# A change to a kernel

A Trainium2 kernel in raw Bass. Each change is traced through the code before it is run; then its result is given, and at the end why.

## The inputs

From the reference program:

~~~python
D_MODEL = 1024
BATCH = 1
SEQ = 256
DEPTH = 2
GRID_W = 64
CTX_LEN = 256
Q_BLOCK = 128
ROPE_THETA = 10000.0
EPS = 1e-6
MLA_HEADS = 4
MLA_Q_LORA = 256
MLA_KV_LORA = 128
MLA_NOPE = 64
MLA_ROPE = 32
MLA_V = 64
MLA_QK = MLA_NOPE + MLA_ROPE
MLA_IN = MLA_Q_LORA + MLA_KV_LORA + MLA_ROPE
GQA_Q_HEADS = 4
GQA_KV_HEADS = 2
GQA_GROUP = GQA_Q_HEADS // GQA_KV_HEADS
GQA_HEAD_DIM = 64
GQA_IN = (GQA_Q_HEADS + 2 * GQA_KV_HEADS) * GQA_HEAD_DIM
ML_HEADS = 4
ML_HEAD_DIM = 64
ML_WIDTH = ML_HEADS * ML_HEAD_DIM
ML_CHUNK = 64
ML_IN = 4 * ML_WIDTH + 4 * ML_HEADS
HY_WIDTH = 256
HY_ORDER = 2
HY_BANDS = 16
HY_FEAT = 1 + 2 * HY_BANDS
HY_HIDDEN = 64
HY_IN = (HY_ORDER + 1) * HY_WIDTH
HY_DECAY_TARGET = 1e-2
HY_SHORT_PCT = 0.3
HY_LONG_PCT = 1.5
N_BRANCH = 4
BRANCH_W = 256
GATE_IN = N_BRANCH * D_MODEL
IN_OFFSETS = (MLA_IN, MLA_IN + GQA_IN, MLA_IN + GQA_IN + ML_IN, MLA_IN + GQA_IN + ML_IN + HY_IN)
D_IN = MLA_IN + GQA_IN + ML_IN + HY_IN + GATE_IN
PEER_HEADS = 8
~~~

The reference program's inputs, by name, type and shape:

~~~text
x: float32 [1, 256, 1024]
c: float32 [1, 1024]
ctx: float32 [1, 256, 1024]
c_ctx: float32 [1024]
ada_w: float32 [2, 1024, 6144]
ada_b: float32 [2, 6144]
norm1: float32 [2, 1024]
norm2: float32 [2, 1024]
w_in: float32 [2, 1024, 6832]
mla_q_norm: float32 [2, 256]
mla_kv_norm: float32 [2, 128]
mla_w_uq: float32 [2, 256, 384]
mla_w_ukv: float32 [2, 128, 512]
mla_qk_norm_q: float32 [2, 96]
mla_qk_norm_k: float32 [2, 96]
gqa_qk_norm_q: float32 [2, 64]
gqa_qk_norm_k: float32 [2, 64]
ml_gate_b: float32 [2, 4, 4]
ml_norm: float32 [2, 4, 64]
hy_conv: float32 [2, 3, 768]
hy_w1: float32 [2, 33, 64]
hy_b1: float32 [2, 64]
hy_freq: float32 [2, 2, 64]
hy_w2: float32 [2, 64, 64]
hy_b2: float32 [2, 64]
hy_w3: float32 [2, 64, 1024]
hy_bias: float32 [2, 2, 256]
w_branch: float32 [2, 4, 256, 1024]
w_out: float32 [2, 1024, 1024]
peer_wq: float32 [2, 1024, 2048]
peer_subkeys: float32 [2, 8, 2, 128, 128]
peer_u: float32 [2, 16384, 1024]
peer_v: float32 [2, 16384, 1024]
~~~

## The kernel

This version passes the check below. Parts that the changes do not touch are left out, as marked.

~~~python
from contextlib import ExitStack, contextmanager
import concourse.bass as bass
from concourse import mybir
F32 = mybir.dt.float32
F32R = mybir.dt.float32r
U32 = mybir.dt.uint32
ALU = mybir.AluOpType
ACT = mybir.ActivationFunctionType
AX = mybir.AxisListType
P = 128
D = 1024
KD = D // P
CTX = 256
LAT = 256
TOK = CTX + LAT
NB = TOK // P
LAYERS = 2
EPS = 1e-6
BANK = 512
BANKS = 8
MLA_Q, MLA_KV, MLA_PE, MLA_NOPE, MLA_V, MLA_H = 256, 128, 32, 64, 64, 4
MLA_QK = MLA_NOPE + MLA_PE
GQA_Q, GQA_KV, HD = 4, 2, 64
ML_H = 4
ML_W = ML_H * HD
# ... lines 26 to 28 left out
O_HY = O_ML + 4 * ML_W + 4 * ML_H
O_GATE = O_HY + 3 * HY_W
# ... lines 31 to 36 stand in the diff
(C_ID, C_ONES, C_BONES, C_TRI_F, C_TRI_B, C_STR_F, C_STR_B, C_NEG_F, C_NEG_B, C_ROT_M, C_ROT_G, C_IOTA,
 C_N) = range(13)
NUMBER = [0, 0]
@contextmanager
def stage(nc, *names):
    NUMBER[0] += 1
    sems = [nc.alloc_semaphore(f"{n}_{NUMBER[0]}") for n in names]
    with nc.Block() as block:
        yield (block, *sems)
    nc.clear_and_free_semaphores(sems)
    nc.all_engine_barrier()
def sbuf(nc, name, shape, dtype):
    NUMBER[1] += 1
    return nc.sbuf_tensor(f"{name}_{NUMBER[1]}", shape, dtype)
class Chain:
    def __init__(self, eng, sem):
        self.eng, self.sem, self.n = eng, sem, 0
    def step(self, ins):
        self.n += 1
        ins.then_inc(self.sem, 1)
    def meet(self):
        self.eng.wait_ge(self.sem, self.n)
    def link(self, ins):
        self.step(ins)
        self.meet()
def split_matmul(nc, out, left, right, first, last):
    nc.tensor.matmul(out, left(0), right(0), start=first, stop=False)
    nc.tensor.matmul(out, left(0), right(1), start=False, stop=False)
    return nc.tensor.matmul(out, left(1), right(0), start=False, stop=last)
# ... lines 66 to 68 left out
def weight_ring(nc, width):
    ring = Mem()
    with ExitStack() as ctx:
        ring.raw = ctx.enter_context(sbuf(nc, "ring_raw", [P, 2, KD, width], F32))
        ring.split = [ctx.enter_context(sbuf(nc, f"ring_split{r}", [P, 2, KD, width], F32R)) for r in range(2)]
        yield ring
def columns(weights, bounds):
    w = weights.rearrange("(k p) n -> p k n", p=P)
    return [w[:, :, lo:hi] for lo, hi in zip(bounds, bounds[1:])]
def setup(nc, m, d):
    with ExitStack() as ctx:
        tok = ctx.enter_context(sbuf(nc, "tok", [P, NB, D], F32))
# ... lines 81 to 83 left out
        (block, consts_in, tok_in, c_in, tok_turned, c_turned, resid_by_act, c_exp, c_copied, dve_own, act_own) = (
            ctx.enter_context(stage(nc, "consts_in", "tok_in", "c_in", "tok_turned", "c_turned", "resid_by_act",
                                    "c_exp", "c_copied", "dve_own", "act_own")))
        @block.sync
        def _(sp):
            sp.dma_start(m.sq[:, :, :], d["k_square"].rearrange("(c p) n -> p c n", p=P)).then_inc(consts_in, 16)
            sp.dma_start(tok[:, 0:2, :], d["ctx"][0].rearrange("(b p) n -> p b n", p=P)).then_inc(tok_in, 16)
            sp.dma_start(tok[:, 2:4, :], d["x"][0].rearrange("(b p) n -> p b n", p=P)).then_inc(tok_in, 16)
            sp.dma_start(crow[0:KD, :], d["c"].rearrange("o (k p) -> (o k) p", p=P)).then_inc(c_in, 16)
            sp.dma_start(crow[KD:, :], d["c_ctx"].rearrange("(k p) -> k p", p=P)).then_inc(c_in, 16)
# ... lines 94 to 107 left out
        def _(act):
            act.wait_ge(c_turned, 1)
            act.wait_ge(c_copied, 1)
            nc.scalar.activation(cexp[:, :], craw[:, :], ACT.Exp, scale=-1.0).then_inc(c_exp, 1)
            for k in range(KD):
                act.wait_ge(tok_turned, k + 1)
                nc.scalar.copy(m.resid[:, k, :], m.ps[:, k % 4, :]).then_inc(resid_by_act, 1)
# ... lines 115 to 127 left out
MCH = 256
class SideModulation:
    def __init__(self, nc, m, weights, lo, hi, raw, row, banks, turned_bank, ins, passed, mult, out, turned):
        self.nc, self.m, self.lo, self.n = nc, m, lo, (hi - lo) // MCH
        self.weights = weights.rearrange("(k p) n -> p k n", p=P)
        self.raw, self.row, self.banks, self.turned_bank = raw, row, banks, turned_bank
        self.ins, self.passed, self.mult, self.out, self.turned = ins, passed, mult, out, turned
# ... lines 135 to 137 left out
        at = self.lo + j * MCH
# ... lines 139 to 150 left out
    def turn(self, pe, j):
        nc, m = self.nc, self.m
        pe.wait_ge(self.out, j + 1)
        for q in range(MCH // P):
            at = 2 * (j * (MCH // P) + q)
# ... lines 156 to 158 left out
    def copy(self, act, j):
        nc, m = self.nc, self.m
        act.wait_ge(self.mult, j + 1)
        if j >= 2:
            act.wait_ge(self.turned, j - 1)
        nc.scalar.copy(self.row[:, j % 2, :], m.ps[0:2, self.banks[j % 2], 0:MCH]).then_inc(self.out, 1)
# ... lines 165 to 168 left out
    for v, at in ((V_N1, KD), (V_N2, 4 * KD)):
# ... lines 170 to 193 left out
def modulation(nc, m, d):
    CH = 512
    NCH = 2 * D // CH
    RING = 3
    vecs = small_vectors(d, 0)
    with ExitStack() as ctx:
# ... lines 200 to 217 left out
        def _(act):
            act.wait_ge(zeroed, 1)
            for at, n, w, src, c0 in vecs[len(vecs) // 2:]:
                act.dma_start(vrow[at:at + n, c0:c0 + w], src).then_inc(vecs_in, 16)
            for c in range(NCH):
                act.wait_ge(chunk_mult, c + 1)
                nc.scalar.copy(mrow[:, c * CH:(c + 1) * CH], m.ps[0:2, c % 2, :]).then_inc(row_out, 1)
        @block.tensor
        def _(pe):
            def turn(c):
# ... lines 228 to 245 left out
            nc.tensor.transpose(m.ps[:, 6, 0:P], vrow[:, :], m.sq[:, C_ID, :]).then_inc(vecs_turned, 1)
        @block.vector
        def _(dve):
            own = Chain(dve, dve_own)
            nc.vector.memset(vrow[:, :], 0.0).then_inc(zeroed, 1)
            dve.wait_ge(vecs_turned, 1)
# ... lines 252 to 265 stand in the diff
        w_ins = (w_in0, w_in1)
        width = chunks[0].shape[2]
# ... lines 268 to 270 left out
        def _(sp):
            for c in range(2):
                sp.dma_start(raw[c], chunks[c]).then_inc(w_ins[c], 16)
        @block.scalar
        def _(act):
            for k in range(KD):
                if k >= 3:
                    act.wait_ge(summed, k - 2)
                nc.scalar.activation(sq[:, k % 3, t0:], m.resid[:, k, t0:], ACT.Square).then_inc(squared, 1)
            act.wait_ge(scaled, 1)
            nc.scalar.activation(rs[:, t0:], rs[:, t0:], ACT.Sqrt).then_inc(rooted, 1)
            for c in range(2):
                act.wait_ge(w_ins[c], 16)
# ... lines 284 to 297 stand in the diff
            for k in range(KD):
                pe.wait_ge(squared, k + 1)
                nc.tensor.matmul(m.ps[:, 0, 0:T], m.sq[:, C_ONES, :], sq[:, k % 3, t0:], start=(k == 0),
                                 stop=(k == KD - 1)).then_inc(summed, 1)
        @block.vector
        def _(dve):
            own = Chain(dve, dve_own)
            dve.wait_ge(summed, KD)
            nc.vector.tensor_scalar(rs[:, t0:], m.ps[:, 0, 0:T], 1.0 / D, EPS, ALU.mult, ALU.add).then_inc(scaled, 1)
            dve.wait_ge(rooted, 1)
            own.link(nc.vector.reciprocal(rs[:, t0:], rs[:, t0:]))
            for k in range(KD):
# ... lines 310 to 319 stand in the diff
CW = 272
def input_projection(nc, m, d, hs, t, l, q0, ring):
    wide = lambda dst: [(dst, slice(0, P))]
    chunks = [
# ... lines 324 to 339 left out
    groups = []
    for c, (_, _, fm, tm) in enumerate(chunks):
# ... lines 342 to 344 left out
    with ExitStack() as ctx:
        raw, w = ring.raw, ring.split
        gbias = ctx.enter_context(sbuf(nc, "gbias", [1, 16], F32))
        (block, heads_in, bias_in, group_mult, act_out, dve_out, w_rounded, w_rested, w_in0, w_in1) = ctx.enter_context(
            stage(nc, "heads_in", "bias_in", "group_mult", "act_out", "dve_out", "w_rounded", "w_rested", "w_in0", "w_in1"))
        w_ins = (w_in0, w_in1)
# ... lines 351 to 363 left out
        def _(pool):
            for c, (_, n, _, _) in list(enumerate(chunks))[1:]:
                if c >= 2:
                    pool.wait_ge(w_rounded, c - 1)
                nc.gpsimd.tensor_tensor(w[c % 2][:, 1, :, 0:n], raw[:, c % 2, :, 0:n],
                                        w[c % 2][:, 0, :, 0:n].bitcast(F32), ALU.subtract).then_inc(w_rested, 1)
        @block.tensor
        def _(pe):
            pe.wait_ge(bias_in, 16)
            seen = 0
            for i, (c, kind, grp, b) in enumerate(groups):
# ... lines 375 to 379 left out
                at = grp[0] - chunks[c][0]
# ... lines 381 to 396 left out
        def out_of(i):
            _, kind, grp, b = groups[i]
# ... lines 399 to 418 left out
        def _(dve):
            for i in range(1, len(groups), 2):
                dve.wait_ge(group_mult, i + 1)
                for dst, src in out_of(i):
                    ins = nc.vector.tensor_copy(dst, src)
                ins.then_inc(dve_out, 1)
# ... lines 425 to 428 left out
        sq = ctx.enter_context(sbuf(nc, "sq", [P, 3, TOK], F32))
        rs = ctx.enter_context(sbuf(nc, "rs", [P, 3, TOK], F32))
        xn = ctx.enter_context(sbuf(nc, "xn", [P, 2, TOK], F32))
# ... lines 432 to 444 left out
        sums = (0, 1, 4)
# ... lines 446 to 449 left out
        def _(sp):
            for i in range(len(tiles)):
                for j in share(i):
                    side.load(sp, j)
# ... lines 454 to 585 left out
def attention(nc, m, t, blocks):
    SC = {0: MLA_QK ** -0.5, 1: HD ** -0.5}
    units = []
    for h in range(4):
        half = 64 * (h % 2)
# ... lines 591 to 595 left out
        half, kv = 64 * (h % 2), h // 2
# ... lines 597 to 608 left out
        (block, scored, maxed, exped, normed, turned, turn_out, summed, y_out, dve_own) = ctx.enter_context(stage(
            nc, "scored", "maxed", "exped", "normed", "turned", "turn_out", "summed", "y_out", "dve_own"))
# ... lines 611 to 688 left out
ORDER = {0: (0, 1, 2, 3), 1: (1, 0, 3, 2)}
# ... lines 690 to 702 left out
        at = ctx.enter_context(sbuf(nc, "aT", [P, 2, TOK], F32))
        st = ctx.enter_context(sbuf(nc, "stat", [P, 6, N], F32))
        hh = ctx.enter_context(sbuf(nc, "h", [P, NB, ML_W], F32))
        h2 = ctx.enter_context(sbuf(nc, "h2", [P, NB, ML_W], F32))
# ... lines 707 to 721 left out
        def _(sp):
            sp.dma_start(t.feat[:, :], d["k_feat"]).then_inc(hy_in, 16)
            sp.dma_start(t.w1[:, :], d["hy_w1"][l]).then_inc(hy_in, 16)
            sp.dma_start(t.w2[:, :], d["hy_w2"][l]).then_inc(hy_in, 16)
            sp.dma_start(t.w3[:, :], d["hy_w3"][l]).then_inc(hy_in, 16)
            sp.dma_start(t.dec[:, :, :], d["k_decay"].rearrange("(a p) n -> p a n", p=P)).then_inc(hy_in, 16)
            sp.wait_ge(hy_in, 80)
# ... lines 729 to 950 left out
        sb = lambda name, shape: ctx.enter_context(sbuf(nc, name, shape, F32))
# ... lines 952 to 973 left out
        def _(pool):
            pool.wait_ge(wg_rounded, 1)
            nc.gpsimd.tensor_tensor(flat(ring.split[0][:, 1]), flat(ring.raw[:, 0]), flat(ring.split[0][:, 0]).bitcast(F32),
                                    ALU.subtract)
        @block.sync
        def _(sp):
            sp.dma_start(dft[:, :, :, :], d["k_dft"].rearrange("c (a p) n -> p c a n", p=P)).then_inc(k_in, 16)
            for c in range(2):
                load_gates(sp, d, l, ring, c, wg_ins)
            sp.wait_ge(wg_in1, 32)
# ... lines 984 to 1167 left out
def merge(nc, m, d, hs, t, l, t0, ring):
    T = TOK - t0
    halves = [(kind, lo, hi) for kind, lo, hi in ((1, 0, CTX), (0, CTX, TOK)) if lo >= t0]
    steps = GATE_STEPS
    PAIRS = len(steps) // 2
    with ExitStack() as ctx:
        raw, wg = ring.raw, [ring.split[0], ctx.enter_context(sbuf(nc, "wg_split1", [P, 2, KD, 2, P], F32R))]
        wb = ctx.enter_context(sbuf(nc, "w_branch", [P, 2, N_BRANCH * 2, P], F32))
        wo = ctx.enter_context(sbuf(nc, "w_out", [P, 2, KD, P], F32))
        acc = ctx.enter_context(sbuf(nc, "merged", [P, KD, TOK], F32))
# ... lines 1178 to 1203 left out
        def _(pool):
            for c in range(1, PAIRS):
                pool.wait_ge(rounded, c)
                flat = lambda x: x.rearrange("p k i n -> p (k i n)")
                nc.gpsimd.tensor_tensor(flat(wg[c % 2][:, 1]), flat(raw[:, c % 2]), flat(wg[c % 2][:, 0]).bitcast(F32),
                                        ALU.subtract).then_inc(rested, 1)
# ... lines 1210 to 1255 left out
        def _(dve):
            for n, (k, i) in enumerate(steps):
# ... lines 1258 to 1271 left out
                nc.vector.tensor_tensor(acc[:, k, t0:], acc[:, k, t0:], pr[:, n % 2, t0:], ALU.add).then_inc(acc_done, 1)
            for k in range(KD):
                dve.wait_ge(o_mult, k + 1)
                for kind, lo, hi in halves:
                    ins = nc.vector.scalar_tensor_tensor(
                        out=m.resid[:, k, lo:hi], in0=m.ps[:, 4 + k % 4, lo - t0:hi - t0],
# ... lines 1278 to 1284 stand in the diff
    with ExitStack() as ctx:
        sb = lambda name, shape, dt=F32: ctx.enter_context(sbuf(nc, name, shape, dt))
# ... lines 1287 to 1302 left out
        part = sb("part", [P, 2, nb, TOPK], U32)
        partf = sb("partf", [P, 2, nb, TOPK])
# ... lines 1305 to 1315 stand in the diff
        side = l + 1 < LAYERS and SideModulation(nc, m, d["ada_w"][l + 1], 0, 6 * D, m_raw, m_row, (6, 7), 2,
                                                 (m_in0, m_in1), 0, m_mult, m_out, m_turned)
# ... lines 1318 to 1321 left out
        def _(sp):
            def load_wq(c):
                if c >= 3:
                    sp.wait_ge(rested, c - 2)
# ... lines 1326 to 1355 left out
        def _(pe):
# ... lines 1357 to 1367 left out
            def scores(h):
                for c in range(2):
# ... lines 1370 to 1372 left out
                    for n in range(nb):
                        at = (tb0 + n) * P
# ... lines 1375 to 1379 left out
            for q in range(4):
# ... lines 1381 to 1384 left out
                ins.then_inc(sk_turned, 1)
            pe.wait_ge(sk_out, 4)
# ... lines 1387 to 1391 left out
                    side.multiply(pe, j)
            if side:
# ... lines 1394 to 1406 stand in the diff
                for c in range(2):
                    act.wait_ge(q_mult, 2 * h + c + 1)
                    if h >= 2:
                        act.wait_ge(s_mult, 2 * (h - 2) + c + 1)
                    nc.scalar.copy(qT[:, h % 2, c, t0:], m.ps[:, c, 0:T]).then_inc(q_out, 1)
                if h + 2 < PH:
                    act.wait_ge(wq_ins[h % 2], 16 * (h // 2 + 1))
                    act.wait_ge(q_mult, 2 * (h + 1))
                    nc.scalar.copy(wq[h % 2][:, 0], raw[:, h % 2]).then_inc(rounded, 1)
# ... lines 1416 to 1420 left out
            for h in range(PH):
                for c in range(2):
# ... lines 1423 to 1425 left out
                    nc.scalar.copy(sc[:, h % 2, c, :, :].rearrange("p a b -> p (a b)"), m.ps[:, 4 + c, 0:T]
                                   ).then_inc(s_out, 1)
# ... lines 1428 to 1431 left out
            if side:
                act.wait_ge(m_turned, side.n)
                nc.scalar.copy(m.products[:, :, :].rearrange("p j r -> p (j r)"), m.ps[:, 2, 0:12 * KD]
                               ).then_inc(products_out, 1)
                act.wait_ge(vecs_turned, 1)
# ... lines 1437 to 1447 stand in the diff
            def top16(rows, val, idx, src, src2):
                for r in rows:
# ... lines 1450 to 1461 left out
            def keys(h):
# ... lines 1463 to 1498 left out
            dve.wait_ge(g_exp, 1)
            if side:
                dve.wait_ge(products_out, 1)
                dve.wait_ge(vecs_out, 1)
                finish_modulation(nc, m, own, m.products, m.products[:, :, :].rearrange("p j r -> p (j r)"), 0, 6 * KD)
# ... lines 1504 to 1766 stand in the diff
        block, turned, copied, stored = ctx.enter_context(stage(nc, "turned", "copied", "stored"))
        @block.tensor
        def _(pe):
            for b in range(2):
                for k in range(KD):
                    ins = nc.tensor.transpose(m.ps[:, 2 * b + k // 4, (k % 4) * P:(k % 4 + 1) * P],
                                              m.resid[:, k, CTX + b * P:CTX + (b + 1) * P], m.sq[:, C_ID, :])
                    if k % 4 == 3:
                        ins.then_inc(turned, 1)
        @block.scalar
        def _(act):
            for i in range(4):
                act.wait_ge(turned, i + 1)
                nc.scalar.copy(tok[:, i // 2, (i % 2) * 512:(i % 2) * 512 + 512], m.ps[:, i, :]).then_inc(copied, 1)
        @block.sync
        def _(sp):
            sp.wait_ge(copied, 4)
            sp.dma_start(out[0].rearrange("(b p) n -> p b n", p=P), tok[:, :, :]).then_inc(stored, 16)
# ... lines 1785 to 1791 stand in the diff
        sb = lambda name, shape: ctx.enter_context(sbuf(nc, name, shape, F32))
        m.ps = ctx.enter_context(nc.psum_tensor("ps", [P, BANKS, BANK], F32))
        m.sq = sb("squares", [P, C_N, P])
        m.resid = sb("resid", [P, KD, TOK])
        m.cond = sb("cond", [P, KD, 2])
        m.vec = sb("vec", [P, V_ROWS])
        m.mod = sb("mod", [P, 6 * KD, 2])
# ... lines 1799 to 1801 left out
        for l in range(LAYERS):
            last = l == LAYERS - 1
            own0 = CTX if last else 0
            if l == 0:
                modulation(nc, m, d)
            with sbuf(nc, "h_split", [P, 2, KD, TOK], F32R) as hs:
                with ExitStack() as inner:
# ... lines 1809 to 1830 left out
                    ring = Mem()
                    ring.raw = inner.enter_context(sbuf(nc, "wg_raw", [P, 2, KD, 2, P], F32))
# ... lines 1833 to 1844 stand in the diff
        "mla_w_uq", "mla_w_ukv", "mla_qk_norm_q", "mla_qk_norm_k", "gqa_qk_norm_q", "gqa_qk_norm_k", "ml_gate_b",
        "ml_norm", "hy_conv", "hy_w1", "hy_b1", "hy_freq", "hy_w2", "hy_b2", "hy_w3", "hy_bias", "w_branch", "w_out",
        "peer_wq", "peer_subkeys", "peer_u", "peer_v"]
def _constants():
# ... lines 1849 to 1853 left out
    for name, base, half, n in (("m", MLA_NOPE, 8, 2), ("g", 0, 16, 4)):
        a = np.zeros((P, P), f)
        for s in range(n):
            for j in range(half):
                lo = base + s * 2 * half + j
# ... lines 1859 to 1868 left out
    for i, (base, half, reps) in enumerate(((MLA_NOPE, 8, 1), (0, 16, 2))):
        inv = (f(10000.0) ** (-np.arange(0, 2 * half, 2, dtype=f) / f(2 * half))).astype(f)
        for rep in range(reps):
            for ax in range(2):
                ang = (pos[ax].astype(f)[:, None] * inv).T
                for side in range(2):
                    at = base + rep * HD + ax * 2 * half + side * half
# ... lines 1876 to 1901 left out
~~~

## The check

Each version is built for the chip and then run in the instruction-level simulator with its race detector on. The run must end, and the outputs must be finite and agree with the reference within bounds. A version can fail by a data race, a semaphore race, a deadlock, NaN or inf, wrong values, a read of memory that it has not written, or a refusal by the build. The simulator fills memory that was never written with NaN and refuses most reads of bytes that still belong to an earlier tile. The race detector takes semaphore waits and drains, with what follows from them, as order. Queue order serves between TensorE's matmuls and transposes, except in the row-tile case below; on another engine it does not order a compute instruction's write after an earlier compute instruction's read, whatever the distance. It also counts as data races, when nothing orders them, two engines on one PSUM bank and 32-partition quadrant, reads included; two matmuls from different row tiles of one tiling mode into one bank and quadrant; and two Pool instructions in which different Q7 cores both read or both write the same 16 partitions, the cores being counted from each operand's start partition. A wait on an engine's compute instruction covers its earlier compute instructions. Most reads of SBUF or PSUM bytes last written under another tensor's name are refused, padding included.

## Change 1, to the kernel above

~~~diff
--- before.py
+++ after.py
@@ -31,6 +31,7 @@
 N_BRANCH = 4
 PH, NK, TOPK = 8, 128, 16
 HC = 2 * PH
+EXPERTS = NK * NK
 V_ADAB, V_N1, V_N2, V_CONV, V_HYB = 0, 48, 56, 64, 82
 V_MQ, V_MKV, V_MLN, V_QKQ, V_QKK, V_GQ, V_GK = 86, 88, 89, 91, 92, 93, 94
 V_B1, V_B2, V_FREQ, V_ROWS = 95, 96, 97, 99
@@ -252,14 +253,15 @@
             own.link(nc.vector.tensor_copy(m.vec[:, :], m.ps[:, 6, 0:V_ROWS]))
             dve.wait_ge(mods_turned, NCH)
             finish_modulation(nc, m, own, m.mod, m.ps[:, 7, 0:4 * KD], 0, 2 * KD)
-def mod_norm(nc, m, hs, at, t0, ring, chunks):
+def mod_norm(nc, m, hs, at, t0, ring, chunks, kept=None):
     T = TOK - t0
     halves = [(kind, lo, hi) for kind, lo, hi in ((1, 0, CTX), (0, CTX, TOK)) if lo >= t0]
     with ExitStack() as ctx:
         sq = ctx.enter_context(sbuf(nc, "sq", [P, 3, TOK], F32))
         rs = ctx.enter_context(sbuf(nc, "rs", [P, TOK], F32))
         xn = ctx.enter_context(sbuf(nc, "xn", [P, TOK], F32))
-        h = ctx.enter_context(sbuf(nc, "h", [P, 3, TOK], F32))
+        HB = KD if kept is not None else 3
+        h = kept if kept is not None else ctx.enter_context(sbuf(nc, "h", [P, HB, TOK], F32))
         (block, squared, summed, scaled, rooted, normed, rounded, rested, dve_own, w_in0, w_in1, w_rounded
          ) = ctx.enter_context(stage(nc, "squared", "summed", "scaled", "rooted", "normed", "rounded", "rested",
                                      "dve_own", "w_in0", "w_in1", "w_rounded"))
@@ -284,14 +286,14 @@
                 nc.scalar.copy(split[c][:, 0], raw[c]).then_inc(w_rounded, 1)
             for k in range(KD):
                 act.wait_ge(normed, k + 1)
-                nc.scalar.copy(hs[:, 0, k, t0:], h[:, k % 3, t0:]).then_inc(rounded, 1)
+                nc.scalar.copy(hs[:, 0, k, t0:], h[:, k % HB, t0:]).then_inc(rounded, 1)
         @block.gpsimd
         def _(pool):
             pool.wait_ge(w_rounded, 1)
             nc.gpsimd.tensor_tensor(split[0][:, 1], raw[0], split[0][:, 0].bitcast(F32), ALU.subtract)
             for k in range(KD):
                 pool.wait_ge(rounded, k + 1)
-                nc.gpsimd.tensor_tensor(hs[:, 1, k, t0:], h[:, k % 3, t0:], hs[:, 0, k, t0:].bitcast(F32),
+                nc.gpsimd.tensor_tensor(hs[:, 1, k, t0:], h[:, k % HB, t0:], hs[:, 0, k, t0:].bitcast(F32),
                                         ALU.subtract).then_inc(rested, 1)
         @block.tensor
         def _(pe):
@@ -310,10 +312,10 @@
                 if k >= 1:
                     dve.wait_ge(normed, k)
                 own.link(nc.vector.tensor_tensor(xn[:, t0:], m.resid[:, k, t0:], rs[:, t0:], ALU.mult))
-                if k >= 3:
-                    dve.wait_ge(rested, k - 2)
+                if k >= HB:
+                    dve.wait_ge(rested, k - HB + 1)
                 for kind, lo, hi in halves:
-                    ins = nc.vector.tensor_scalar(h[:, k % 3, lo:hi], xn[:, lo:hi],
+                    ins = nc.vector.tensor_scalar(h[:, k % HB, lo:hi], xn[:, lo:hi],
                                                   m.mod[:, at + KD + k, kind:kind + 1],
                                                   m.mod[:, at + k, kind:kind + 1], ALU.mult, ALU.add)
                 ins.then_inc(normed, 1)
@@ -1278,7 +1280,7 @@
                         scalar=m.mod[:, 2 * KD + k, kind:kind + 1], in1=m.resid[:, k, lo:hi], op0=ALU.mult, op1=ALU.add)
                 ins.then_inc(o_out, 1)
 QCH = 2 * P
-def peer_select(nc, m, d, hs, sel, l, t0, ring):
+def peer_select(nc, m, d, hs, chosen, share_of, l, t0, ring):
     T = TOK - t0
     tb0 = t0 // P
     nb = NB - tb0
@@ -1305,11 +1307,10 @@
         eq = sb("eq", [P, 2, nb, TOPK, TOPK])
         pick = sb("pick", [P, nb, 3, P])
         dn = sb("dn", [P, nb, PH])
-        (block, sk_in, sk_turned, sk_out, q_mult, q_out, s_mult, s_out, s_used, diffed, g_exp, picked, p_turned,
-         p_out, dve_own, rounded, rested, wq_in0, wq_in1, m_in0, m_in1, m_mult, m_out, m_turned,
+        (block, sk_in, sk_turned, sk_out, q_mult, q_out, s_mult, s_out, s_used, diffed, g_exp, dve_own, rounded, rested, wq_in0, wq_in1, m_in0, m_in1, m_mult, m_out, m_turned,
          zeroed, vecs_in, vecs_turned, vecs_out, products_out, placed, keyed) = ctx.enter_context(
              stage(nc, "sk_in", "sk_turned", "sk_out", "q_mult", "q_out", "s_mult", "s_out", "s_used", "diffed",
-                   "g_exp", "picked", "p_turned", "p_out", "dve_own", "rounded", "rested", "wq_in0", "wq_in1",
+                   "g_exp", "dve_own", "rounded", "rested", "wq_in0", "wq_in1",
                    "m_in0", "m_in1", "m_mult", "m_out", "m_turned", "zeroed", "vecs_in", "vecs_turned", "vecs_out",
                    "products_out", "placed", "keyed"))
         wq_ins = (wq_in0, wq_in1)
@@ -1394,13 +1395,6 @@
                 side.turn(pe, side.n - 1)
                 pe.wait_ge(vecs_in, 16 * len(vecs))
                 nc.tensor.transpose(m.ps[:, 3, 0:P], vrow[:, :], m.sq[:, C_ID, :]).then_inc(vecs_turned, 1)
-            pe.wait_ge(picked, 1)
-            for n in range(nb):
-                if n >= 2:
-                    pe.wait_ge(p_out, n - 1)
-                for i in range(3):
-                    ins = nc.tensor.transpose(m.ps[:, n % 2, i * P:(i + 1) * P], pick[:, n, i, :], m.sq[:, C_ID, :])
-                ins.then_inc(p_turned, 1)
         @block.scalar
         def _(act):
             def copy_queries(h):
@@ -1437,11 +1431,6 @@
                 nc.scalar.copy(m.vec[:, :], m.ps[:, 3, 0:V_ROWS]).then_inc(vecs_out, 1)
             act.wait_ge(diffed, PH)
             nc.scalar.activation(pick[:, :, 2, :], pick[:, :, 2, :], ACT.Exp).then_inc(g_exp, 1)
-            for n in range(nb):
-                act.wait_ge(p_turned, n + 1)
-                at = (tb0 + n) * P
-                nc.scalar.copy(sel[:, :, at:at + P], m.ps[:, n % 2, 0:3 * P].rearrange("p (a b) -> p a b", a=3)
-                               ).then_inc(p_out, 1)
         @block.vector
         def _(dve):
             own = Chain(dve, dve_own)
@@ -1504,263 +1493,165 @@
             weights = pick[:, :, 2, :].rearrange("p n (h k) -> p n h k", h=PH)
             own.link(nc.vector.tensor_reduce(dn[:, :, :], weights, axis=AX.X, op=ALU.add))
             own.link(nc.vector.reciprocal(dn[:, :, :], dn[:, :, :]))
-            nc.vector.tensor_tensor(weights, weights, dn[:, :, :].unsqueeze(3).to_broadcast([P, nb, PH, TOPK]), ALU.mult
-                                    ).then_inc(picked, 1)
-def peer_weights(nc, m, sel, wd, t0):
-    GRP = 4
-    STEP = 16
-    TURNS = P // STEP
-    G = STEP // GRP
-    BY_POOL = tuple(range(STEP // 2))
-    done = lambda who, g: len([s for s in who if s < (g + 1) * GRP])
-    blocks = list(range(t0 // P, NB))
+            nc.vector.tensor_tensor(share_of[:, :, :].rearrange("p n (h k) -> p n h k", h=PH), weights,
+                                    dn[:, :, :].unsqueeze(3).to_broadcast([P, nb, PH, TOPK]), ALU.mult)
+            own.link(nc.vector.scalar_tensor_tensor(out=pick[:, :, 0, :], in0=pick[:, :, 0, :], scalar=float(NK),
+                                                    in1=pick[:, :, 1, :], op0=ALU.mult, op1=ALU.add))
+            nc.vector.tensor_scalar(chosen[:, :, :], pick[:, :, 0, :], float(l * EXPERTS), None, ALU.add)
+def peer_gather(nc, m, d, h, chosen, share_of, l, t0):
+    nb = (TOK - t0) // P
+    SLOTS = PH * TOPK
+    GRP = TOPK
+    RING = 12
+    DIAG = 6
+    groups = [(n, g) for n in range(nb) for g in range(PH)]
+    NG = len(groups)
+    u_rows = d["peer_u"].rearrange("l e n -> (l e) n")
+    v_rows = d["peer_v"].rearrange("l e n -> (l e) n")
+    kind_of = lambda n: 1 if t0 + n * P < CTX else 0
     with ExitStack() as ctx:
-        ia = ctx.enter_context(sbuf(nc, "hot_i", [P, STEP, P], F32))
-        ib = ctx.enter_context(sbuf(nc, "hot_j", [P, STEP, P], F32))
-        wsb = ctx.enter_context(sbuf(nc, "w_block", [P, 2, P, P], F32))
-        keys = ctx.enter_context(sbuf(nc, "keys", [P, STEP], F32))
-        (block, slots_seen, keys_in, hot_i, hot_j, w_mult, w_out, w_stored0, w_stored1) = ctx.enter_context(
-            stage(nc, "slots_seen", "keys_in", "hot_i", "hot_j", "w_mult", "w_out", "w_stored0", "w_stored1"))
-        w_stored = (w_stored0, w_stored1)
+        sb = lambda name, shape, dt=F32: ctx.enter_context(sbuf(nc, name, shape, dt))
+        ht = sb("h_rows", [P, nb, D])
+        us = sb("u_rows", [P, RING, D])
+        vs = sb("v_rows", [P, RING, D])
+        dots = sb("dots", [P, nb * SLOTS])
+        ge = sb("gelu", [P, nb * SLOTS])
+        co = sb("coef", [P, nb * SLOTS])
+        dg = sb("diag", [P, DIAG, P])
+        ob = sb("out_rows", [P, 2, D])
+        (block, h_turned, h_out, u_dotted, gelu_done, coef_done, diag_done, v_summed, o_copied, o_turned, o_added,
+         *ins_) = ctx.enter_context(stage(
+             nc, "h_turned", "h_out", "u_dotted", "gelu_done", "coef_done", "diag_done", "v_summed", "o_copied",
+             "o_turned", "o_added", *[f"u_in{r}" for r in range(RING)], *[f"v_in{r}" for r in range(RING)]))
+        u_in, v_in = ins_[:RING], ins_[RING:]
+        @block.gpsimd
+        def _(pool):
+            def fetch_u(i, q):
+                n, g = groups[i]
+                s = i * GRP + q
+                if s >= RING:
+                    pool.wait_ge(u_dotted, s - RING + 1)
+                nc.gpsimd.indirect_dma_start(us[:, s % RING, :], None, u_rows, bass.IndirectOffsetOnAxis(
+                    chosen[:, n, g * GRP + q:g * GRP + q + 1], 0)).then_inc(u_in[s % RING], 16)
+            def fetch_v(i, q):
+                n, g = groups[i]
+                s = i * GRP + q
+                if s >= RING:
+                    pool.wait_ge(v_summed, s - RING + 1)
+                nc.gpsimd.indirect_dma_start(vs[:, s % RING, :], None, v_rows, bass.IndirectOffsetOnAxis(
+                    chosen[:, n, g * GRP + q:g * GRP + q + 1], 0)).then_inc(v_in[s % RING], 16)
+            for i in range(NG + 1):
+                for q in range(GRP):
+                    if i < NG:
+                        fetch_u(i, q)
+                    if i >= 1:
+                        fetch_v(i - 1, q)
+        @block.tensor
+        def _(pe):
+            def turn_h(n):
+                if n >= 2:
+                    pe.wait_ge(h_out, n - 1)
+                for k in range(KD):
+                    ins = nc.tensor.transpose(m.ps[:, 4 + 2 * (n % 2) + k // 4, (k % 4) * P:(k % 4 + 1) * P],
+                                              h[:, k, t0 + n * P:t0 + (n + 1) * P], m.sq[:, C_ID, :])
+                ins.then_inc(h_turned, 1)
+            def sums(i):
+                n, g = groups[i]
+                if g == 0 and n >= 2:
+                    pe.wait_ge(o_copied, n - 1)
+                for q in range(GRP):
+                    s = i * GRP + q
+                    pe.wait_ge(v_in[s % RING], 16 * (s // RING + 1))
+                    pe.wait_ge(diag_done, s + 1)
+                    for half in range(2):
+                        ins = nc.tensor.matmul(m.ps[:, 2 * (n % 2) + half, :], dg[:, s % DIAG, :],
+                                               vs[:, s % RING, half * BANK:(half + 1) * BANK],
+                                               start=(g == 0 and q == 0), stop=(g == PH - 1 and q == GRP - 1))
+                    ins.then_inc(v_summed, 1)
+            def turn_out(n):
+                pe.wait_ge(o_copied, n + 1)
+                if n == 0:
+                    pe.wait_ge(h_out, nb)
+                if n >= 2:
+                    pe.wait_ge(o_added, n - 1)
+                for k in range(KD):
+                    ins = nc.tensor.transpose(m.ps[:, 4 + 2 * (n % 2) + k // 4, (k % 4) * P:(k % 4 + 1) * P],
+                                              ob[:, n % 2, k * P:(k + 1) * P], m.sq[:, C_ID, :])
+                ins.then_inc(o_turned, 1)
+            for n in range(nb):
+                turn_h(n)
+            for i in range(NG):
+                sums(i)
+                if i % PH == 0 and i >= PH:
+                    turn_out(i // PH - 1)
+            turn_out(nb - 1)
+        @block.scalar
+        def _(act):
+            def copy_h(n):
+                act.wait_ge(h_turned, n + 1)
+                for half in range(2):
+                    ins = nc.scalar.copy(ht[:, n, half * BANK:(half + 1) * BANK], m.ps[:, 4 + 2 * (n % 2) + half, :])
+                ins.then_inc(h_out, 1)
+            def gelu(i):
+                act.wait_ge(u_dotted, (i + 1) * GRP)
+                nc.scalar.activation(ge[:, i * GRP:(i + 1) * GRP], dots[:, i * GRP:(i + 1) * GRP],
+                                     ACT.Gelu_apprx_tanh).then_inc(gelu_done, 1)
+            def diagonals(i):
+                act.wait_ge(coef_done, i + 1)
+                for q in range(GRP):
+                    s = i * GRP + q
+                    if s >= DIAG:
+                        act.wait_ge(v_summed, s - DIAG + 1)
+                    nc.scalar.activation(dg[:, s % DIAG, :], m.sq[:, C_ID, :], ACT.Copy, scale=co[:, s:s + 1]
+                                         ).then_inc(diag_done, 1)
+            def copy_out(n):
+                act.wait_ge(v_summed, (n + 1) * SLOTS)
+                if n >= 2:
+                    act.wait_ge(o_turned, n - 1)
+                for half in range(2):
+                    ins = nc.scalar.copy(ob[:, n % 2, half * BANK:(half + 1) * BANK], m.ps[:, 2 * (n % 2) + half, :])
+                ins.then_inc(o_copied, 1)
+            for n in range(nb):
+                copy_h(n)
+            for i in range(NG):
+                if i >= 1:
+                    diagonals(i - 1)
+                gelu(i)
+                if i >= PH and i % PH == 0:
+                    copy_out(i // PH - 1)
+            diagonals(NG - 1)
+            copy_out(nb - 1)
         @block.vector
         def _(dve):
-            dve.sem_inc(w_mult, G)
-            for n, b in enumerate(blocks):
-                with dve.Fori(0, TURNS) as i:
-                    for s in range(STEP):
-                        if s % GRP == 0:
-                            dve.wait_ge(w_mult, i * G + (n * TURNS * G + s // GRP + 1))
-                        tok = i * STEP + (b * P + s)
-                        if s % GRP == 0 and s not in BY_POOL:
-                            nc.vector.tensor_tensor(
-                                ib[:, s:s + GRP, :], m.sq[:, C_IOTA:C_IOTA + 1, :].to_broadcast([P, GRP, P]),
-                                sel[:, 1, bass.ds(tok, GRP)].unsqueeze(2).to_broadcast([P, GRP, P]), ALU.is_equal)
-                        nc.vector.tensor_scalar(ia[:, s, :], m.sq[:, C_IOTA, :], sel[:, 0, bass.ds(tok, 1)],
-                                                sel[:, 2, bass.ds(tok, 1)], ALU.is_equal, ALU.mult).then_inc(hot_i, 1)
-        @block.gpsimd
-        def _(pool):
-            for n, b in enumerate(blocks):
-                with pool.Fori(0, TURNS) as i:
-                    nc.gpsimd.tensor_copy(keys[:, :], sel[:, 1, bass.ds(i * STEP + b * P, STEP)]).then_inc(keys_in, 1)
-                    pool.wait_ge(keys_in, i + (n * TURNS + 1))
-                    for s in BY_POOL:
-                        if s % GRP == 0:
-                            pool.wait_ge(w_mult, i * G + (n * TURNS * G + s // GRP + 1))
-                            pool.sem_inc(slots_seen, 1)
-                        nc.gpsimd.tensor_scalar(ib[:, s, :], m.sq[:, C_IOTA, :], keys[:, s:s + 1], None,
-                                                ALU.is_equal).then_inc(hot_j, 1)
-                    pool.wait_ge(hot_j, i * len(BY_POOL) + (n * TURNS + 1) * len(BY_POOL))
-        @block.tensor
-        def _(pe):
-            for n, b in enumerate(blocks):
-                with pe.Fori(0, TURNS) as i:
-                    for g in range(G):
-                        pe.wait_ge(hot_i, i * STEP + (n * P + (g + 1) * GRP))
-                        pe.wait_ge(hot_j, i * len(BY_POOL) + (n * TURNS * len(BY_POOL) + done(BY_POOL, g)))
-                        pe.wait_ge(w_out, i * G + (n * TURNS * G + g + 1))
-                        for s in range(GRP):
-                            ins = nc.tensor.matmul(m.ps[:, g, s * P:(s + 1) * P], ib[:, g * GRP + s, :],
-                                                   ia[:, g * GRP + s, :], start=True, stop=True)
-                        ins.then_inc(w_mult, 1)
-        @block.scalar
-        def _(act):
-            act.sem_inc(w_out, G)
-            for n, b in enumerate(blocks):
-                if n >= 2:
-                    act.wait_ge(w_stored[n % 2], 16 * (n // 2))
-                with act.Fori(0, TURNS) as i:
-                    for g in range(G):
-                        act.wait_ge(w_mult, i * G + ((n * TURNS + 1) * G + g + 1))
-                        nc.scalar.copy(wsb[:, n % 2, :, bass.ds(i * STEP + g * GRP, GRP)],
-                                       m.ps[:, g, :].rearrange("p (s i) -> p i s", s=GRP)).then_inc(w_out, 1)
-        @block.sync
-        def _(sp):
-            for n, b in enumerate(blocks):
-                sp.wait_ge(w_out, (n + 1) * TURNS * G + G)
-                sp.dma_start(wd.rearrange("i j t -> j i t")[:, :, b * P:(b + 1) * P], wsb[:, n % 2, :, :]
-                             ).then_inc(w_stored[n % 2], 16)
-            for n in range(max(0, len(blocks) - 2), len(blocks)):
-                sp.wait_ge(w_stored[n % 2], 16 * (n // 2 + 1))
-def peer_experts(nc, m, d, hs, wd, l, t0):
-    T = TOK - t0
-    GRP = 2
-    NG = NK // GRP
-    KO = KD // GRP
-    halves = [(kind, lo, hi) for kind, lo, hi in ((1, 0, CTX), (0, CTX, TOK)) if lo >= t0]
-    ug = d["peer_u"][l].rearrange("(g q j) n -> g j q n", q=GRP, j=P)
-    vg = d["peer_v"][l].rearrange("(g q j) n -> g j q n", q=GRP, j=P)
-    wg = wd.rearrange("(g q) j t -> g j q t", q=GRP)
-    with ExitStack() as ctx:
-        sb = lambda name, shape, dt=F32: ctx.enter_context(sbuf(nc, name, shape, dt))
-        us = [sb(f"u{i}", [P, GRP, D]) for i in range(2)]
-        vs = [sb(f"v{i}", [P, GRP, D]) for i in range(2)]
-        vr = [sb(f"v_split{i}", [P, 2, GRP, D], F32R) for i in range(2)]
-        ws = [sb(f"w{i}", [P, GRP, T]) for i in range(2)]
-        ut = sb("uT", [P, 2, 2, KD * P], F32R)
-        ga = sb("gelu", [P, 2, T])
-        wf = sb("weighted", [P, 2, T])
-        wa = sb("w_split", [P, 2, 2, GRP, T], F32R)
-        acc = sb("experts_out", [P, KD, T])
-        (block, u_in0, u_in1, v_in0, v_in1, w_in0, w_in1, u_turned, u_rounded, u_rested, v_rounded, v_rested, a_mult,
-         gelu_done, weighted, wa_rounded, wa_done, o_mult, o_out, dve_own) = ctx.enter_context(stage(
-             nc, "u_in0", "u_in1", "v_in0", "v_in1", "w_in0", "w_in1", "u_turned", "u_rounded", "u_rested",
-             "v_rounded", "v_rested", "a_mult", "gelu_done", "weighted", "wa_rounded", "wa_done", "o_mult", "o_out",
-             "dve_own"))
-        u_ins, v_ins, w_ins = (u_in0, u_in1), (v_in0, v_in1), (w_in0, w_in1)
-        def ahead(work, pair, r, q, first, last):
-            if q + 1 < GRP:
-                work(pair, r, q + 1, first)
-            elif r == 0:
-                work(pair, 1, 0, first)
-            elif not last:
-                work(pair + 1, 0, 0, False)
-        def pairs(engine, group):
-            group(0, 0, True, False)
-            group(0, 1, True, False)
-            with engine.Fori(1, NG // 2 - 1) as i:
-                group(i, 0, False, False)
-                group(i, 1, False, False)
-            group(NG // 2 - 1, 0, False, True)
-            group(NG // 2 - 1, 1, False, True)
-        @block.sync
-        def _(sp):
-            def pair(i, first):
-                for r in range(2):
-                    g = 2 * i + r
-                    if not first:
-                        sp.wait_ge(u_turned, i * (2 * GRP) + (r - 1) * GRP)
-                    sp.dma_start(us[r][:, :, :], ug[g]).then_inc(u_ins[r], 16)
-                    if not first:
-                        sp.wait_ge(wa_done, i * (2 * GRP) + (r - 1) * GRP)
-                    sp.dma_start(ws[r][:, :, :], wg[g][:, :, t0:]).then_inc(w_ins[r], 16)
-                    if not first:
-                        sp.wait_ge(v_rested, i * 2 + (r - 1))
-                    sp.dma_start(vs[r][:, :, :], vg[g]).then_inc(v_ins[r], 16)
-            pair(0, True)
-            with sp.Fori(1, NG // 2) as i:
-                pair(i, False)
-        @block.gpsimd
-        def _(pool):
-            def pair(i):
-                for r in range(2):
-                    pool.wait_ge(v_rounded, i * 2 + (r + 1))
-                    nc.gpsimd.tensor_tensor(vr[r][:, 1], vs[r][:, :, :], vr[r][:, 0].bitcast(F32), ALU.subtract
-                                            ).then_inc(v_rested, 1)
-            pair(0)
-            with pool.Fori(1, NG // 2) as i:
-                pair(i)
-        @block.tensor
-        def _(pe):
-            def turn(pair, r, q, first):
-                n = pair * (2 * GRP) + (r * GRP + q)
-                if q == 0:
-                    pe.wait_ge(u_ins[r], pair * 16 + 16)
-                if not (first and r == 0):
-                    pe.wait_ge(u_rested, n - 1)
+            def coefficients(i):
+                n, g = groups[i]
+                dve.wait_ge(gelu_done, i + 1)
+                nc.vector.tensor_tensor(co[:, i * GRP:(i + 1) * GRP], ge[:, i * GRP:(i + 1) * GRP],
+                                        share_of[:, n, g * GRP:(g + 1) * GRP], ALU.mult).then_inc(coef_done, 1)
+            def add_out(n):
+                dve.wait_ge(o_turned, n + 1)
+                lo = t0 + n * P
                 for k in range(KD):
-                    ins = nc.tensor.transpose(m.ps[:, 2 * q + k // 4, (k % 4) * P:(k % 4 + 1) * P],
-                                              us[r][:, q, k * P:(k + 1) * P], m.sq[:, C_ID, :])
-                ins.then_inc(u_turned, 1)
-            def activations(pair, r, q, first):
-                n = pair * (2 * GRP) + (r * GRP + q)
-                pe.wait_ge(u_rested, n + 1)
-                if not (first and r == 0):
-                    pe.wait_ge(gelu_done, n - 1)
-                for k in range(KD):
-                    ins = split_matmul(nc, m.ps[:, 4 + q, 0:T], lambda s: ut[:, q, s, k * P:(k + 1) * P],
-                                       lambda s: hs[:, s, k, t0:], k == 0, k == KD - 1)
-                ins.then_inc(a_mult, 1)
-            def outputs(pair, r, q, first):
-                if q == 0:
-                    pe.wait_ge(wa_done, pair * (2 * GRP) + r * GRP)
-                    pe.wait_ge(v_rested, pair * 2 + r)
-                for k in range(KO * q, KO * q + KO):
-                    if not (first and r == 1 and k < 2):
-                        pe.wait_ge(o_out, pair * (2 * KD) + ((r - 1) * KD + k - 1))
-                    for e in range(GRP):
-                        ins = split_matmul(nc, m.ps[:, 6 + k % 2, 0:T], lambda s: vr[1 - r][:, s, e, k * P:(k + 1) * P],
-                                           lambda s: wa[:, 1 - r, s, e, :], e == 0, e == GRP - 1)
-                    ins.then_inc(o_mult, 1)
-            def group(pair, r, first, last):
+                    ins = nc.vector.scalar_tensor_tensor(
+                        out=m.resid[:, k, lo:lo + P],
+                        in0=m.ps[:, 4 + 2 * (n % 2) + k // 4, (k % 4) * P:(k % 4 + 1) * P],
+                        scalar=m.mod[:, 5 * KD + k, kind_of(n):kind_of(n) + 1], in1=m.resid[:, k, lo:lo + P],
+                        op0=ALU.mult, op1=ALU.add)
+                ins.then_inc(o_added, 1)
+            for i, (n, g) in enumerate(groups):
+                if g == 0:
+                    dve.wait_ge(h_out, n + 1)
                 for q in range(GRP):
-                    ahead(turn, pair, r, q, first, last)
-                    activations(pair, r, q, first)
-                    if not (first and r == 0):
-                        outputs(pair, r, q, first)
-            turn(0, 0, 0, True)
-            pairs(pe, group)
-            for q in range(GRP):
-                outputs(NG // 2, 0, q, False)
-        @block.scalar
-        def _(act):
-            def round_u(pair, r, q, first):
-                n = pair * (2 * GRP) + (r * GRP + q)
-                act.wait_ge(u_turned, n + 1)
-                if not (first and r == 0):
-                    act.wait_ge(a_mult, n - 1)
-                for b in range(2):
-                    nc.scalar.copy(ut[:, q, 0, b * BANK:(b + 1) * BANK], m.ps[:, 2 * q + b, :]).then_inc(u_rounded, 1)
-            def group(pair, r, first, last):
-                for q in range(GRP):
-                    n = pair * (2 * GRP) + (r * GRP + q)
-                    ahead(round_u, pair, r, q, first, last)
-                    if q == 0:
-                        act.wait_ge(v_ins[r], pair * 16 + 16)
-                        if not first:
-                            act.wait_ge(o_mult, pair * (2 * KD) + (r - 1) * KD)
-                    ins = nc.scalar.copy(vr[r][:, 0, q], vs[r][:, q, :])
-                    if q == GRP - 1:
-                        ins.then_inc(v_rounded, 1)
-                    act.wait_ge(a_mult, n + 1)
-                    if not (first and r == 0):
-                        act.wait_ge(weighted, n - 1)
-                    nc.scalar.activation(ga[:, q, :], m.ps[:, 4 + q, 0:T], ACT.Gelu_apprx_tanh).then_inc(gelu_done, 1)
-            round_u(0, 0, 0, True)
-            pairs(act, group)
-        @block.vector
-        def _(dve):
-            def add_out(pair, r, q):
-                for k in range(KO * q, KO * q + KO):
-                    dve.wait_ge(o_mult, pair * (2 * KD) + ((r - 1) * KD + k + 1))
-                    nc.vector.tensor_tensor(acc[:, k, :], acc[:, k, :], m.ps[:, 6 + k % 2, 0:T], ALU.add).then_inc(o_out, 1)
-            def rest_u(pair, r, q, first):
-                n = pair * (2 * GRP) + (r * GRP + q)
-                for b in range(2):
-                    dve.wait_ge(u_rounded, n * 2 + (b + 1))
-                    ins = nc.vector.tensor_tensor(ut[:, q, 1, b * BANK:(b + 1) * BANK], m.ps[:, 2 * q + b, :],
-                                                  ut[:, q, 0, b * BANK:(b + 1) * BANK].bitcast(F32), ALU.subtract)
-                ins.then_inc(u_rested, 1)
-            def weigh(pair, r, q, first):
-                n = pair * (2 * GRP) + (r * GRP + q)
-                if q == 0:
-                    dve.wait_ge(w_ins[r], pair * 16 + 16)
-                    if not first:
-                        dve.wait_ge(o_mult, pair * (2 * KD) + (r - 1) * KD)
-                dve.wait_ge(gelu_done, n + 1)
-                nc.vector.tensor_tensor(wf[:, q, :], ga[:, q, :], ws[r][:, q, :], ALU.mult).then_inc(weighted, 1)
-                dve.wait_ge(weighted, n + 1)
-                nc.vector.tensor_copy(wa[:, r, 0, q, :], wf[:, q, :]).then_inc(wa_rounded, 1)
-                dve.wait_ge(wa_rounded, n + 1)
-                nc.vector.tensor_tensor(wa[:, r, 1, q, :], wf[:, q, :], wa[:, r, 0, q, :].bitcast(F32), ALU.subtract
-                                        ).then_inc(wa_done, 1)
-            def group(pair, r, first, last):
-                for q in range(GRP):
-                    ahead(rest_u, pair, r, q, first, last)
-                    if not (first and r == 0):
-                        add_out(pair, r, q)
-                    weigh(pair, r, q, first)
-            own = Chain(dve, dve_own)
-            own.link(nc.vector.memset(acc[:, :, :], 0.0))
-            rest_u(0, 0, 0, True)
-            pairs(dve, group)
-            for q in range(GRP):
-                add_out(NG // 2, 0, q)
-            dve.wait_ge(o_out, NG * KD)
-            for k in range(KD):
-                for kind, lo, hi in halves:
-                    nc.vector.scalar_tensor_tensor(
-                        out=m.resid[:, k, lo:hi], in0=acc[:, k, lo - t0:hi - t0],
-                        scalar=m.mod[:, 5 * KD + k, kind:kind + 1], in1=m.resid[:, k, lo:hi], op0=ALU.mult, op1=ALU.add)
+                    s = i * GRP + q
+                    dve.wait_ge(u_in[s % RING], 16 * (s // RING + 1))
+                    nc.vector.tensor_tensor_reduce(us[:, s % RING, :], us[:, s % RING, :], ht[:, n, :], 1.0, 0.0,
+                                                   ALU.mult, ALU.add, dots[:, s:s + 1]).then_inc(u_dotted, 1)
+                    if q == 1 and i >= 1:
+                        coefficients(i - 1)
+                if g == 2 and n >= 1:
+                    add_out(n - 1)
+            coefficients(NG - 1)
+            add_out(nb - 1)
 def store(nc, m, out):
     with ExitStack() as ctx:
         tok = ctx.enter_context(sbuf(nc, "tok", [P, 2, D], F32))
@@ -1785,7 +1676,6 @@
             sp.wait_ge(stored, 16)
 def build(nc, d, out):
     NUMBER[:] = [0, 0]
-    wd = nc.dram_tensor("peer_w", (NK, NK, TOK), F32, kind="Internal").ap()
     m = Mem()
     t = Mem()
     with ExitStack() as ctx:
@@ -1833,12 +1723,15 @@
                     ring.split = [inner.enter_context(sbuf(nc, "wg_split0", [P, 2, KD, 2, P], F32R))]
                     hyena(nc, m, d, t, l, (1,) if last else (0, 1), ring)
                     merge(nc, m, d, hs, t, l, own0, ring)
-                with sbuf(nc, "sel", [P, 3, TOK], F32) as sel:
+                nb = NB - own0 // P
+                with ExitStack() as inner:
+                    h2 = inner.enter_context(sbuf(nc, "h2", [P, KD, TOK], F32))
+                    chosen = inner.enter_context(sbuf(nc, "chosen", [P, nb, PH * TOPK], U32))
+                    share_of = inner.enter_context(sbuf(nc, "share_of", [P, nb, PH * TOPK], F32))
                     with weight_ring(nc, QCH) as ring:
-                        mod_norm(nc, m, hs, 3 * KD, own0, ring, columns(d["peer_wq"][l], (0, QCH, 2 * QCH)))
-                        peer_select(nc, m, d, hs, sel, l, own0, ring)
-                    peer_weights(nc, m, sel, wd, own0)
-                peer_experts(nc, m, d, hs, wd, l, own0)
+                        mod_norm(nc, m, hs, 3 * KD, own0, ring, columns(d["peer_wq"][l], (0, QCH, 2 * QCH)), h2)
+                        peer_select(nc, m, d, hs, chosen, share_of, l, own0, ring)
+                    peer_gather(nc, m, d, h2, chosen, share_of, l, own0)
                 m.mod, m.products = m.products, m.mod
         store(nc, m, out)
 _INS = ["x", "c", "ctx", "c_ctx", "ada_w", "ada_b", "norm1", "norm2", "w_in", "mla_q_norm", "mla_kv_norm",
~~~

### Trace

1. The diff, hunk by hunk.
 - `EXPERTS = NK * NK` is 16384.
 - `mod_norm` takes `kept`; `HB` is KD = 8 with it, otherwise 3, and it sets the slots of `h` and the `rested` wait.
 - `peer_select` loses `picked`, `p_turned`, `p_out`, the PE transposes into banks 0 and 1, and the ACT copies into `sel`. It gains writes of `share_of` (F32) and `chosen` (U32).
 - `peer_weights`, `peer_experts` and the DRAM tensor `wd` go.
 - `peer_gather` comes: rings `us` and `vs` (12 slots), `dg` (6), `ob` (2), `ht`, `dots`, `ge`, `co`, banks 0-7, and 11 + 24 semaphores.
 - `build` allocates `h2`, `chosen`, `share_of` and changes the calls.

2. `mod_norm`. With `HB = 8`, `if k >= HB` never holds, and k = 0..7 each write their own `h[:, k % HB, lo:hi]`. Is a wait lost? No slot is written twice, so none is needed. Without `kept`, HB = 3 gives `rested, k - 3 + 1` = k - 2, the old count. `xn` keeps `dve.wait_ge(normed, k)`. In layer 1 only columns 256..511 of `h2` are written. `turn_h` reads `h[:, k, t0 + n * P:...]` with t0 = 256, so no unwritten column is read.

3. Tail of `peer_select`. Are the writes of `pick[:, :, 0, :]` and `pick[:, :, 1, :]`, in left-out DVE lines, complete before the new `scalar_tensor_tensor` reads them? The two `own.link` steps on `dn` come first, and a wait on an engine's compute instruction covers its earlier compute instructions. This also orders the in-place write of `pick[:, :, 0, :]` after earlier reads. The write of `share_of` reads plane 2 and `dn`, both settled by `g_exp` and the link. The last `tensor_scalar` reads plane 0 after its own link. ACT's Exp touches plane 2 only and precedes `g_exp`.

4. Index values. The old code made `ia` from plane 0 (i), `ib` from plane 1 (j), stored `wd[i, j, t]`, and took expert row `(g q j)` = 128 i + j. The new index is `pick0 * 128 + pick1 + l * 16384`. The greatest is 32767, exact in fp32 and within the rows of `"l e n -> (l e) n"`. `pick[:, n, i, :]` used to be transposed to put tokens on columns, so tokens lie on partitions before it, which is what a `[P, 1]` offset per partition needs.

5. Removed waits. `picked`, `p_turned` and `p_out` vanish with both sides in the printed code. `chosen` and `share_of` have no semaphore of their own; `stage` ends its Block and runs `nc.all_engine_barrier()` before `peer_gather` reads them.

6. Ring `us`. s = 0..11 are fetched freely. s = 12 waits `u_dotted >= 1`, so slot 0 has been dotted; s = 200 (slot 8) waits 189, i.e. slots through 188 = 200 - 12; s = 511 waits 500. DVE waits `u_in[s % 12] >= 16 * (s // 12 + 1)`: s = 12 gives 32, s = 511 gives 688. Can two DMAs share one of these counts in flight? The second is issued only after the dot that waited for the first, so no. The in-place write of `us` is one pattern on itself, and the next DMA waits for it.

7. Ring `vs`, and `dg`. Slot reuse waits `v_summed, s - 11`, and the increment is on the second half's matmul, which covers the first. `dg` at s = 6 waits `v_summed >= 1`, at s = 511 waits 506. PE waits `diag_done, s + 1`. The product `dg^T @ vs` is co[token] times that token's row, all F32.

8. Does the Pool order, `fetch_u(i, q)` then `fetch_v(i - 1, q)`, close a cycle?
 - i = 0: u slots 12..15 need dots 1..4, which need nothing else. ACT `gelu(0)` waits 16.
 - i = 1: `fetch_u(1, 0)` waits 5 dots; `fetch_v(0, 0)` waits nothing. DVE does s = 16, 17, then `coefficients(0)` on `gelu_done >= 1`. ACT's `diagonals(0)` then runs, PE sums. `fetch_v(0, 12)` waits `v_summed >= 1`, met. `fetch_u(1, 15)` waits 20 dots: s = 18, 19 follow the coefficients.
 - ACT's `diagonals(0)` at q = 15 waits `v_summed >= 10`, needing `fetch_v(0, 9)`, which follows `fetch_u(1, 9)` with 14 dots. Met.
 - `gelu(1)` waits 32 dots, after `diagonals(0)`; nothing in that group of dots waits for it, since `coefficients(1)` is in group 2.
 - i = 8: `diagonals(7)`, `gelu(8)` on 144 dots, `copy_out(0)` on `v_summed >= 128`. `fetch_v(7, 15)` follows `fetch_u(8, 15)`, which needs 132 dots; DVE gets there after `coefficients(7)`.
 - i = NG: only v fetches remain; `coefficients(31)` and `diagonals(31)` feed them. No cycle.

9. Outputs. PE at i = 8 runs `sums(8)` in banks 2, 3, then `turn_out(0)` on `o_copied >= 1`, which ACT gives before `diagonals(8)`. DVE's `add_out(0)` stands at the end of group 10 and needs `sums(8)`, whose coefficients DVE made in group 9. At n = 2, `sums(16)` waits `o_copied >= 1` before restarting banks 0, 1. `turn_out(2)` waits `o_added >= 1` for banks 4, 5. `copy_out(2)` waits `o_turned >= 1` for `ob` slot 0. The tail is `turn_out(nb - 1)`, then `add_out(nb - 1)`. With nb = 2 the same counts hold.

10. Banks. `turn_h(2)` returns to banks 4, 5 after `h_out >= 1`, `turn_out(0)` after `h_out >= nb`. ACT reads 0, 1 while PE writes 2, 3; DVE reads 4, 5 while PE writes 6, 7. No pair shares a bank. By the Trainium skill's PSUM page, `first_mm` clears bits of its own bank only; each half has its bank and starts once per n, and no transpose enters banks 0-3 in this stage.

11. Values. `dots[:, s]` with s = n * 128 + g * 16 + q matches `share_of[:, n, g * 16 + q]`. DVE waits `h_out, n + 1` at g = 0 before reading `ht`. `kind_of` gives 1 for tokens below 256, as `halves` does. The residual uses gate 5 * KD + k, as before.

12. Operands. The gathers are on Pool, as indirect DMA requires, into SBUF, with rows of 4096 bytes. No Pool operand is in PSUM. The per-partition `scale=co[:, s:s + 1]` with Copy is F32 on ACT, a legal pointer operand. `tensor_tensor_reduce` has F32 operands in SBUF. The ACT writes are all 4-byte.

13. Space in `peer_gather`, bytes per partition. `ht` 16384, `us` 49152, `vs` 49152, `dots`, `ge`, `co` 6144, `dg` 3072, `ob` 8192: 132096. `h2` 16384, `chosen` 2048, `share_of` 2048: 20480. `hs` 32768. Printed long-lived tensors: 6144 + 16384 + 64 + 396 + 384 = 23372, plus `products`, probably 384. The sum is 209100 against about 208 KiB (the skill's figure), leaving about 3,700. It fits unless the three left-out lines of `build` hold more than that. In `peer_select` the outer tensors grow from 6144 to 20480; its own tensors are mostly left out, so that total cannot be formed.

14. Weighing. No race, cycle, unwritten read or wrong index was found. The riskiest access is the gather into a reused slot of `vs`, closed by `pool.wait_ge(v_summed, s - RING + 1)`. The remaining risk is a build refusal: space in `peer_select`, or the builder's terms for the new calls. The forecast is a pass.

Verdict before the run: it passes the check (chance of passing: 77 in 100).

### Result

The version passed the check. It also gave the right result on a Trainium2 chip.

## Why change 1 passed

A near version deadlocked:

~~~text
DeadlockException: Deadlock detected!
simulate(): machine quiescent with 37 timeline(s) still parked — deadlock:
  core 0 I-12762: parked on SemWait { wait: SyncWait { sync_type: semaphore, id: 105, ant_name: Some("diag_done_12"), wait_mode: sem_ge_imm, wait_value: Some(1), wait_reg: None }, receive_overhead_ns: 29 }
  core 0 I-14866: parked on SemWait { wait: SyncWait { sync_type: semaphore, id: 102, ant_name: Some("u_dotted_12"), wait_mode: sem_ge_imm, wait_value: Some(32), wait_reg: None }, receive_overhead_ns: 8 }
[cut]
~~~

From that version to this one:

~~~diff
--- before.py
+++ after.py
@@ -1615,9 +1615,9 @@
                 copy_h(n)
             for i in range(NG):
-                gelu(i)
-                if i >= 2 and (i - 1) % PH == 0:
-                    copy_out((i - 1) // PH - 1)
                 if i >= 1:
                     diagonals(i - 1)
+                gelu(i)
+                if i >= PH and i % PH == 0:
+                    copy_out(i // PH - 1)
             diagonals(NG - 1)
             copy_out(nb - 1)
~~~

The easiest break is a cycle through the one Pool queue that feeds both rings. `fetch_v(0, 12)` waits `v_summed >= 1`. It stands between `fetch_u(1, 12)` and `fetch_u(1, 13)`, so until it is met only u rows s = 0..28 are issued, which allows 29 dots.

The near version's ACT ran `gelu(1)` before `diagonals(0)`, and `gelu(1)` waits `u_dotted >= 32`. That count cannot come. Without `diagonals(0)`, PE's `pe.wait_ge(diag_done, s + 1)` for s = 0 never passes, so `v_summed` stays 0. The message shows waits on `diag_done_12` for 1 and on `u_dotted_12` for 32. It names no engines, but the code puts these on PE and ACT. The Pool wait is likely in the cut part.

Here `diagonals(i - 1)` precedes `gelu(i)`. The first six diagonals of `diagonals(0)` need only `coef_done >= 1` (the later ones wait for `v_summed` of 1 to 10, from v rows that Pool issues before its wait), and DVE gives that after the dot of s = 17, once `gelu(0)` has run on 16 dots. `gelu(0)` precedes `diagonals(0)` on ACT. PE then sums s = 0 and Pool's wait passes. The rule comes from the code's waits and each engine's program order, and the message confirms the blocked counts. The chip result was also right.

The trace in hindsight. The forecast was right. Step 8 decided it. It ran `fetch_v(0, 12)`, placed `coefficients(0)` after s = 17, and noted "`gelu(1)` waits 32 dots, after `diagonals(0)`", which is the order that differs in the near version. Step 14 names the `vs` slot wait as riskiest; that wait is one edge of the near version's cycle.

Step 1 is false: "11 + 24 semaphores". The stage names 10, from `h_turned` to `o_added`, plus 24, so 34.

Steps 13 and 14 left doubts about space and about the builder's terms for the new calls. `build` has left-out lines, and the total for `peer_select` could not be formed. The result settles that this build is accepted and that its space suffices. Step 3 rested partly on left-out DVE writes of `pick`; the pass shows no race there.

To carry over. When one queue fetches for two rings in turn, count how far the first ring gets while the second ring's reuse wait is unmet, and check that no engine on which that wait's increments depend, directly or through other engines' waits, first waits for a larger count of the first ring.
